# A change to a kernel

A Trainium2 kernel in Tile. Each change is traced through the code before it is run; then its result is given, and at the end why.

## The inputs

From the reference program:

~~~python
D_MODEL = 1024
BATCH = 1
SEQ = 256
DEPTH = 1
DA_HEAD_DIM = 128
DA_HEADS = D_MODEL // (2 * DA_HEAD_DIM)
SW_HEAD_DIM = 64
SW_HEADS = D_MODEL // SW_HEAD_DIM
SW_KV_HEADS = SW_HEADS // 8
WINDOW = 128
Q_BLOCK = 128
N_EXPERTS = 32
TOP_K = 4
D_FF = D_MODEL
SWIGLU_LIMIT = 7.0
SWIGLU_ALPHA = 1.702
MOE_BLOCK = 256
LN_EPS = 1e-5
DEEPNORM_ALPHA = (2.0 * DEPTH) ** 0.25
DEEPNORM_BETA = (8.0 * DEPTH) ** -0.25
NEG_INF = -1e30
DA_QK_COLS = DA_HEADS * 2 * DA_HEAD_DIM
DA_V_COLS = DA_HEADS * 2 * DA_HEAD_DIM
SW_Q_COLS = SW_HEADS * SW_HEAD_DIM
SW_KV_COLS = SW_KV_HEADS * SW_HEAD_DIM
D_IN = 2 * DA_QK_COLS + DA_V_COLS + SW_Q_COLS + 2 * SW_KV_COLS + 2 * D_MODEL
kernel_name = 'hybrid_diffattn_swa_moe_deepnorm'
_drawn_inputs = setup_inputs
def setup_inputs(seed: int = 0) -> dict:
    key = jax.random.key(seed)
    ks = jax.random.split(key, 14)
    f32 = jnp.float32
    x = jax.random.normal(ks[0], (BATCH, SEQ, D_MODEL), f32)
    col_scale = jnp.concatenate([
        jnp.ones((2 * DA_QK_COLS,), f32),
        jnp.full((DA_V_COLS,), DEEPNORM_BETA, f32),
        jnp.ones((SW_Q_COLS + SW_KV_COLS,), f32),
        jnp.full((SW_KV_COLS,), DEEPNORM_BETA, f32),
        jnp.ones((2 * D_MODEL,), f32)])
    w_in = jax.random.normal(ks[1], (DEPTH, D_MODEL, D_IN), f32) * (D_MODEL ** -0.5) * col_scale
    w_o = jax.random.normal(ks[2], (DEPTH, D_MODEL, D_MODEL), f32) * (D_MODEL ** -0.5) * DEEPNORM_BETA
    lambda_qk = jax.random.normal(ks[3], (DEPTH, 4, DA_HEAD_DIM), f32) * 0.1
    subln_g = 1.0 + 0.02 * jax.random.normal(ks[4], (DEPTH, 2 * DA_HEAD_DIM), f32)
    sinks = 0.5 * jax.random.normal(ks[5], (DEPTH, SW_HEADS), f32)
    ln_g = 1.0 + 0.02 * jax.random.normal(ks[6], (DEPTH, 2, D_MODEL), f32)
    ln_b = 0.02 * jax.random.normal(ks[7], (DEPTH, 2, D_MODEL), f32)
    w_router = jax.random.normal(ks[8], (DEPTH, D_MODEL, N_EXPERTS), f32) * (D_MODEL ** -0.5)
    b_router = 0.01 * jax.random.normal(ks[9], (DEPTH, N_EXPERTS), f32)
    w_up = jax.random.normal(ks[10], (DEPTH, N_EXPERTS, D_MODEL, 2 * D_FF), f32) * (D_MODEL ** -0.5) * DEEPNORM_BETA
    b_up = 0.01 * jax.random.normal(ks[11], (DEPTH, N_EXPERTS, 2 * D_FF), f32)
    w_down = jax.random.normal(ks[12], (DEPTH, N_EXPERTS, D_FF, D_MODEL), f32) * (D_FF ** -0.5) * DEEPNORM_BETA
    b_down = 0.01 * jax.random.normal(ks[13], (DEPTH, N_EXPERTS, D_MODEL), f32)
    return {'x': x, 'w_in': w_in, 'w_o': w_o, 'lambda_qk': lambda_qk, 'subln_g': subln_g,
            'sinks': sinks, 'ln_g': ln_g, 'ln_b': ln_b, 'w_router': w_router, 'b_router': b_router,
            'w_up': w_up, 'b_up': b_up, 'w_down': w_down, 'b_down': b_down}
def setup_inputs(seed=0):
    import zlib
    import numpy as np
    out = dict(_drawn_inputs(seed))
    spreads = {}
    factors = {'subln_g': 22.805, 'sinks': 37.13, 'b_router': 7.803, 'b_up': 26.671, 'b_down': 8.0}
    for name, (base, spread) in spreads.items():
        noise = np.random.default_rng([zlib.crc32(name.encode()), seed]).standard_normal(out[name].shape)
        drawn = base * np.exp(spread * noise) if base else spread * noise
        out[name] = jnp.asarray(drawn.astype(out[name].dtype))
    for name, factor in factors.items():
        out[name] = (out[name] * factor).astype(out[name].dtype)
    return out
~~~

## The kernel

This version passes the check below. Parts that the changes do not touch are left out, as marked.

~~~python
import math
from contextlib import ExitStack
import concourse.bass as bass
import concourse.tile as tile
from concourse import mybir
from concourse._compat import with_exitstack
from concourse.masks import make_identity
F32 = mybir.dt.float32
F32R = mybir.dt.float32r
BF = mybir.dt.bfloat16
I32 = mybir.dt.int32
U32 = mybir.dt.uint32
AF = mybir.ActivationFunctionType
OP = mybir.AluOpType
AX = mybir.AxisListType
PSUM = bass.MemoryType.PSUM
ALPHA = 2.0 ** 0.25
EPS = 1e-5
LAM_INIT = 0.8 - 0.6 * math.exp(0.0)
BIG = 1e30
NOT_HERE = 1000.0
def _rows(src, p, offset, row, n):
    return bass.AP(tensor=src.tensor, offset=src.offset + offset, ap=[[row, p], [1, n]])
@with_exitstack
def tile_hybrid(ctx, tc, x, w_in, w_o, lambda_qk, subln_g, sinks, ln_g, ln_b,
                w_router, b_router, w_up, b_up, w_down, b_down, out):
    nc = tc.nc
    D = 1024
    NE = 32
    S = 64
    Q = 32
    NX = (256 - S) // Q
    keep = ctx.enter_context(tc.tile_pool(name="keep", bufs=1, side="left"))
    slots_a = ctx.enter_context(tc.tile_pool(name="slots_a", bufs=1, side="left"))
    ctx.enter_context(tc.manual_schedule())
    def pool(stack, name, side="right", **kw):
        return stack.enter_context(tc.tile_pool(name=name, bufs=1, side=side, reuse_waits="tile", **kw))
    ident = keep.tile([128, 128], F32, name="ident")
    make_identity(nc, ident)
    iota_s = keep.tile([128, S], F32, name="iota_s")
    nc.gpsimd.iota(iota_s, pattern=[[1, S]], base=-int(NOT_HERE), channel_multiplier=0,
                   allow_small_or_imprecise_dtypes=True)
    iota_e = keep.tile([128, NE], F32, name="iota_e")
    nc.gpsimd.iota(iota_e, pattern=[[1, NE]], base=0, channel_multiplier=0, allow_small_or_imprecise_dtypes=True)
    mhalf = keep.tile([128, 8], F32, name="mhalf")
    nc.gpsimd.memset(mhalf, -0.5)
    ones = keep.tile([128, 128], BF, name="ones")
    nc.gpsimd.memset(ones, 1.0)
    bits = keep.tile([1, NE], F32, name="bits")
    tri = keep.tile([128, 128], BF, name="tri")
    hs = keep.tile([128, 2, 3, 8, 128], BF, name="hs")
    rankp = keep.tile([128, 2, NE], F32, name="rankp")
    gmat = keep.tile([128, 2, NE], F32, name="gmat")
    over = keep.tile([1, 4], I32, name="over")
    extra = keep.tile([1, NE], I32, name="extra")
    top = keep.tile([128, 2, 8], F32, name="top")
    idx = keep.tile([128, 2, 8], U32, name="idx")
    count = keep.tile([1, NE], F32, name="count")
    bups = keep.tile([96, 2048], BF, name="bups")
    sel = keep.tile([96, NE], BF, name="sel")
    def rstd_of(dst, var):
        nc.vector.tensor_scalar(dst, var, EPS, None, op0=OP.add)
        nc.gpsimd.tensor_tensor(dst, dst, mhalf[:, :1], OP.pow)
    first = [slots_a.tile([128, 8, D], F32, name=f"w{k}") for k in range(3)]
    ring = [first[1], None, first[2], first[0], None]
    def load(k, parts=None, n=None):
        e, i = divmod(k, 3)
        if e >= NE:
            return
        n = n or (4 if k > 3 * NE - 8 else 2)
        c = 8192 // n
        src = (w_up, e * D * 2048 + i * 8192, 16384) if i < 2 else (w_down, e * D * D, 8192)
        for part in parts or range(n):
            if k == 3 * NE - 1:
                ch, jh = divmod(part, 2)
                cs = slice(ch * 512, (ch + 1) * 512)
                nc.sync.dma_start(out=ring[k % 5][:, 4 * jh:4 * jh + 4, cs],
                                  in_=w_down[0, e].rearrange("(p j) c -> p j c", j=8)[:, 4 * jh:4 * jh + 4, cs])
            else:
                nc.sync.dma_start(out=ring[k % 5].rearrange("p j c -> p (j c)")[:, part * c:(part + 1) * c],
                                  in_=_rows(src[0], 128, src[1] + part * c, src[2], c))
    def weights(e):
        u = [ring[(3 * e + i) % 5].rearrange("p (j a) c -> p j (a c)", a=2) for i in range(2)]
        return u[0], u[1], ring[(3 * e + 2) % 5]
# ... lines 85 to 88 left out
    pp = hpsum.enter_context(tc.tile_pool(name="pp", bufs=2, side="left", space=PSUM, reuse_waits="tile"))
    ps = sc_x.enter_context(tc.tile_pool(name="ps", bufs=4, side="right", space=PSUM, reuse_waits="tile"))
    xn = wk.tile([128, 2, D], F32, name="xn", tag="bigK")
# ... lines 92 to 95 left out
    def load_cols(t, c0, n, a=0):
        nc.sync.dma_start(out=t[:, :, a:a + n], in_=w_in[0, :, c0:c0 + n].rearrange("(j p) c -> p j c", p=128))
# ... lines 98 to 103 left out
    bu = wk.tile([96, 2048], F32, name="bu", tag="bigV")
    for k in range(3):
        nc.sync.dma_start(out=bu[32 * k:32 * k + 32, :], in_=b_up[0])
    lq = wa.tile([128, 4, 128], F32, name="lq", tag="s", bufs=4)
    nc.sync.dma_start(out=lq, in_=_rows(lambda_qk, 128, 0, 0, 512).rearrange("p (a b) -> p a b", a=4))
    sub = wk.tile([128, 256], F32, name="sub")
    nc.sync.dma_start(out=sub, in_=_rows(subln_g, 128, 0, 0, 256))
    sink = wk.tile([128, 16], F32, name="sink")
    nc.sync.dma_start(out=sink, in_=_rows(sinks, 128, 0, 0, 16))
    w_kv = hp.tile([128, 8, 256], F32, name="w_kv", tag="bigO")
# ... lines 114 to 116 left out
    wr = hp.tile([128, 8, NE], F32, name="wr")
    nc.sync.dma_start(out=wr, in_=w_router[0].rearrange("(j p) e -> p j e", p=128))
    br = hp.tile([128, NE], F32, name="br")
    nc.sync.dma_start(out=br, in_=_rows(b_router, 128, 0, 0, NE))
    fold = hp.tile([128, NE], F32, name="fold")
    dist = wk.tile([128, 256], F32, name="dist")
    nc.gpsimd.iota(dist, pattern=[[-1, 256]], base=128, channel_multiplier=1, allow_small_or_imprecise_dtypes=True)
    far = wa.tile([128, 256], F32, name="far", tag="a", bufs=2)
    distw = wk.tile([128, 256], F32, name="distw")
# ... lines 126 to 130 left out
    def cut(src, shape, by):
        hi = hp.tile(shape, F32R, name="hi", bufs=2)
        lo = hp.tile(shape, F32R, name="lo", bufs=2)
        nc.scalar.copy(hi, src)
        by.tensor_sub(lo, src, hi)
        return hi, lo
    def src_of(w, kind, g, by):
        if kind == "t":
            return cut(w[:, :, g * 128:(g + 1) * 128], [128, 8, 128], by)
        ch, jq = g // 4, g % 4
        return cut(w[:, 2 * jq:2 * jq + 2, ch * 512:(ch + 1) * 512], [128, 2, 512], by)
    pieces = []
    made = {}
    def prefetch(i):
        if i < len(pieces) and i not in made:
            made[i] = src_of(*pieces[i])
    def add(w, kind, groups, by):
        i = len(pieces)
        pieces.extend((w, kind, g, by) for g in groups)
        return i
    def proj_t(i):
        hi, lo = made.pop(i)
        p = pp.tile([128, 512], F32, name="pj")
        for n, (a, b) in enumerate(((hi, xh), (hi, xl), (lo, xh))):
            for j in range(8):
                nc.tensor.matmul(p[:, :256], a[:, j, :], b[:, j, :], start=(j == 0 and n == 0),
                                 stop=(j == 7 and n == 2))
        return p[:, :256]
    def proj_n(i, jq, acc):
        hi, lo = made.pop(i)
        for tts in ((0,), (1,)) if jq in (0, 3) else ((0, 1),):
            for n, (a, b) in enumerate(((xh, hi), (xl, hi), (xh, lo))):
                for jj in range(2):
                    j = 2 * jq + jj
                    for tt in tts:
                        nc.tensor.matmul(acc[tt], a[:, j, tt * 128:(tt + 1) * 128], b[:, jj, :],
                                         start=(j == 0 and n == 0), stop=(j == 7 and n == 2))
    at, aT = {}, {}
    def scores_a(h):
        slope = 2.0 ** (-2.0 * (h + 1))
        for qi in (0, 1):
            K = (qi + 1) * 128
            p = ps.tile([128, 2, 256], F32, name="sc")
# ... lines 174 to 176 left out
            s = wa.tile([128, 2, 256], F32, name="s", bufs=4)
            nc.vector.scalar_tensor_tensor(s[:, :, :K], dist[:, None, 256 - K:].to_broadcast([128, 2, K]),
                                           -slope, p[:, :, :K], op0=OP.mult, op1=OP.add)
            st = wa.tile([128, 6], F32, name="st", bufs=4)
            nc.vector.tensor_reduce(st[:, 0:2], s[:, :, :K], AX.X, OP.max, negate=True)
            at[h, qi] = (s, st, K)
    def exp_a(h):
        for qi in (0, 1):
            s, st, K = at[h, qi]
            for c in range(2):
                nc.scalar.activation(s[:, c, :K], s[:, c, :K], AF.Exp, bias=st[:, c:c + 1],
                                     accum_out=st[:, 2 + c:3 + c])
    def mix_a(h):
        for qi in (0, 1):
            s, st, K = at[h, qi]
            nc.vector.reciprocal(st[:, 4:6], st[:, 2:4])
            nc.vector.tensor_scalar(s[:, 1, :K], s[:, 1, :K], st[:, 5:6], lam, op0=OP.mult, op1=OP.mult)
            a = wa.tile([128, 256], F32, name="a", bufs=2)
            nc.vector.scalar_tensor_tensor(a[:, :K], s[:, 0, :K], st[:, 4:5], s[:, 1, :K],
                                           op0=OP.mult, op1=OP.subtract)
            at[h, qi] = a
    def trans_a(h):
        p = pp.tile([128, 4, 128], F32, name="tr")
        nc.tensor.transpose(p[:, 0, :], at[h, 0][:, :128], ident)
        for k in range(2):
            nc.tensor.transpose(p[:, 1 + k, :], at[h, 1][:, k * 128:(k + 1) * 128], ident)
        aT[h] = wa.tile([128, 3, 128], F32, name="aT", bufs=2)
        nc.scalar.copy(aT[h], p[:, :3, :])
    def out_a(h):
        p = ps.tile([128, 2, 256], F32, name="sc")
        hc = slice(h * 256, (h + 1) * 256)
        nc.tensor.matmul(p[:, 0, :], aT[h][:, 0, :], va[:, 0, hc], start=True, stop=True)
        nc.tensor.matmul(p[:, 1, :], aT[h][:, 1, :], va[:, 0, hc], start=True, stop=False)
        nc.tensor.matmul(p[:, 1, :], aT[h][:, 2, :], va[:, 1, hc], start=False, stop=True)
        nc.scalar.copy(oa[:, :, hc], p)
        for qi in range(2):
            j = wa.tile([128, 256], F32, name="junk")
            nc.vector.scalar_tensor_tensor(j, p[:, qi, :], 1.0, oa[:, qi, hc], op0=OP.mult, op1=OP.mult,
                                           accum_out=ss[:, qi, h:h + 1])
    def norm_a():
        nc.vector.tensor_scalar(ss, ss, 1.0 / 256.0, EPS, op0=OP.mult, op1=OP.add)
        nc.gpsimd.tensor_tensor(ss.rearrange("p a b -> p (a b)"), ss.rearrange("p a b -> p (a b)"), mhalf, OP.pow)
    def norm_some(qi, h):
        hc = slice(h * 256, (h + 1) * 256)
        nc.vector.scalar_tensor_tensor(oa[:, qi, hc], oa[:, qi, hc], ss[:, qi, h:h + 1], sub, op0=OP.mult, op1=OP.mult)
# ... lines 222 to 224 left out
    def scores_b(b):
        qi, pr0, npr = batches[b]
        K = (qi + 1) * 128
        sb[b] = wb.tile([128, 2, npr, K], F32, name="sb", bufs=2)
        dd = distw if qi else dist[:, 128:]
        p = [ps.tile([128, npr, K], F32, name="sc") for o in range(2)]
# ... lines 231 to 241 left out
        st = wb.tile([128, 3, 2, npr], F32, name="stb", bufs=2)
# ... lines 243 to 248 left out
    def exp_b(b):
        qi, pr0, npr = batches[b]
        m, sm, es = (stb[b][:, k] for k in range(3))
        for o in range(2):
            for i in range(npr):
                nc.scalar.activation(sb[b][:, o, i, :], sb[b][:, o, i, :], AF.Exp, bias=m[:, o, i:i + 1],
                                     accum_out=sm[:, o, i:i + 1])
        nc.scalar.activation(es, es, AF.Exp)
    def mix_b(b):
        sm, es = stb[b][:, 1], stb[b][:, 2]
        nc.vector.tensor_add(sm, sm, es)
        nc.vector.reciprocal(sm, sm)
        nc.vector.tensor_mul(sb[b], sb[b], sm[:, :, :, None].to_broadcast(list(sb[b].shape)))
    def trans_b(b):
        qi, pr0, npr = batches[b]
        nk = qi + 1
        sbT[b] = wb.tile([128, 2, nk, npr, 128], F32, name="sbT", bufs=2)
        for o in range(2):
            p = pp.tile([128, nk, npr, 128], F32, name="tr")
# ... lines 268 to 274 left out
    def out_b(b):
        qi, pr0, npr = batches[b]
        g = pr0 // 4
        p = ps.tile([128, npr, 128], F32, name="sc")
        for kt in range(qi + 1):
            for o in range(2):
                nc.tensor.matmul(p[o * 64:(o + 1) * 64], vb[:, kt, g * 64:(g + 1) * 64],
                                 sbT[b][:, o, kt], start=(kt == 0), stop=(kt == qi))
        nc.scalar.copy(mT[:, pr0:pr0 + npr, qi * 128:(qi + 1) * 128], p)
    fill = {}
    def at_step(n, f, *a):
        fill.setdefault(n, []).append((f, a))
    def run(n):
        for f, a in fill.pop(n, []):
            f(*a)
# ... lines 290 to 311 left out
    ls = wk.tile([128, 2], F32, name="ls")
    lam = wk.tile([128, 1], F32, name="lam")
# ... lines 314 to 321 left out
    xh = hp.tile([128, 8, 256], F32R, name="xh", tag="xh")
    xl = hp.tile([128, 8, 256], F32R, name="xl", tag="xl")
    for tt in range(2):
        for q in range(2):
            p = pp.tile([128, 4, 128], F32, name="tr")
# ... lines 327 to 334 left out
    qaT = hp.tile([128, 8, 256], F32, name="qaT", tag="bigM")
# ... lines 336 to 344 left out
    kaT = wk.tile([128, 8, 256], F32, name="kaT", tag="bigK")
# ... lines 346 to 361 left out
    kbT = wk.tile([128, 2, 256], F32, name="kbT")
    vb = wk.tile([128, 2, 128], F32, name="vb")
    vbT = wa.tile([128, 256], F32, name="vbT", tag="junk")
# ... lines 365 to 372 left out
    def vb_back():
        p = pp.tile([128, 4, 128], F32, name="tr")
        for tt in range(2):
            nc.tensor.transpose(p[:, tt, :], vbT[:, tt * 128:(tt + 1) * 128], ident)
        nc.scalar.copy(vb, p[:, 0:2, :])
        cut_bu.pop(0)()
    at_step(0, vb_back)
    oa = hp.tile([128, 2, D], F32, name="oa", tag="bigO")
    ss = hp.tile([128, 2, 4], F32, name="ss")
    va = wk.tile([128, 2, D], F32, name="va", tag="bigV")
    def natural(i0, step, evac):
        for ch in range(2):
            acc = [pp.tile([128, 512], F32, name="pj") for _ in range(2)]
            for jq in range(4):
                i = i0 + 4 * ch + jq
                proj_n(i, jq, acc)
                if jq == 3:
                    for tt in range(2):
                        evac(tt, slice(ch * 512, (ch + 1) * 512), acc[tt])
                prefetch(i + 2)
                run(step + 4 * ch + jq)
# ... lines 394 to 397 left out
    qbT = wk.tile([128, 8, 256], F32, name="qbT", tag="bigK")
    mT = hp.tile([128, 8, 256], F32, name="mT", tag="bigM")
# ... lines 400 to 410 left out
    ga = wk.tile([128, 2, D], F32, name="ga", tag="bigV")
# ... lines 412 to 414 left out
    def gate_a(ch):
        cs = slice(ch * 512, (ch + 1) * 512)
        nc.scalar.activation(ga[:, :, cs], ga[:, :, cs], AF.Sigmoid)
        nc.vector.tensor_mul(oa[:, :, cs], oa[:, :, cs], ga[:, :, cs])
    def join(pr):
        p = pp.tile([128, 2, 128], F32, name="tr")
        for tt in range(2):
            nc.tensor.transpose(p[:, tt, :], oa[:, tt, pr * 128:(pr + 1) * 128], ident)
        nc.vector.tensor_mul(mT[:, pr, :], mT[:, pr, :], gb[pr])
        nc.vector.tensor_add(mT[:, pr, :], mT[:, pr, :], p.rearrange("p a b -> p (a b)"))
    for g in range(8):
        p = proj_t(i_gb + g)
        gb[g] = hp.tile([128, 256], F32, name="gbt", bufs=3)
# ... lines 428 to 440 left out
    ring[1] = pool(ctx, "slot_b1", side="left").tile([128, 8, D], F32, name="w3")
    load(1)
    y_pool = ctx.enter_context(tc.tile_pool(name="y_pool", bufs=1, side="right", space=PSUM, reuse_waits="tile"))
    y = [[y_pool.tile([128, 512], F32, name=f"y{tt}{ch}") for ch in range(2)] for tt in range(2)]
    h_t = hp.tile([128, 2, D], F32, name="h_t", tag="xh")
    for tt in range(2):
        nc.sync.dma_start(out=h_t[:, tt, :], in_=x[0, tt * 128:(tt + 1) * 128, :])
    lngb = hp.tile([128, 2, D], F32, name="lngb", tag="xl")
# ... lines 449 to 451 left out
    ident_a = hp.tile([128, 128], F32, name="ident_a")
    nc.gpsimd.tensor_scalar(ident_a, ident, ALPHA, None, op0=OP.mult)
    lg = hp.tile([128, 2, NE], F32, name="lg")
    hereb = hp.tile([128, 2, NE], BF, name="hereb")
    hT = hp.tile([128, 8, 128], F32, name="hT", tag="bigO")
    hst = hp.tile([128, 2, 2, 6], F32, name="hst")
    lT = hp.tile([128, 128], F32, name="lT")
    def project(tt, ch, between=None):
        p = pp.tile([128, 512], F32, name="pj")
        for pr in range(8):
            if between:
                between(pr)
            nc.tensor.matmul(p, mT[:, pr, tt * 128:(tt + 1) * 128], w_out[:, ch, pr, :],
                             start=(pr == 0), stop=(pr == 7))
        cs = slice(ch * 512, (ch + 1) * 512)
        nc.vector.scalar_tensor_tensor(h_t[:, tt, cs], h_t[:, tt, cs], ALPHA, p, op0=OP.mult, op1=OP.add)
        nc.vector.bn_stats(hst[:, tt, ch, :], h_t[:, tt, cs])
    def norm_h(tt):
        mv = hp.tile([128, 3], F32, name="mv", bufs=2)
        nc.vector.bn_aggr(mv[:, 0:2], hst[:, tt])
        rstd_of(mv[:, 2:3], mv[:, 1:2])
        for ch in range(2):
            cs = slice(ch * 512, (ch + 1) * 512)
            nc.vector.scalar_tensor_tensor(h_t[:, tt, cs], h_t[:, tt, cs], mv[:, 0:1], lngb[:, 0, cs],
                                           op0=OP.subtract, op1=OP.mult)
            nc.vector.scalar_tensor_tensor(h_t[:, tt, cs], h_t[:, tt, cs], mv[:, 2:3], lngb[:, 1, cs],
                                           op0=OP.mult, op1=OP.add)
    rests = {}
    def cut_h(tt, k):
        left = rests.get(tt, h_t[:, tt].rearrange("p (i j) -> p j i", j=8))
        if tt not in rests:
            rests[tt] = hp.tile([128, 8, 128], F32, name="res", tag="hi", bufs=2)
        for jh in range(2):
            js = slice(4 * jh, 4 * jh + 4)
            nc.scalar.copy(hs[:, tt, k, js], left[:, js])
        return left
    def left_h(tt, k, left, jh, by):
        js = slice(4 * jh, 4 * jh + 4)
        by.tensor_sub(rests[tt][:, js], left[:, js], hs[:, tt, k, js])
    def turn_h(tt, q):
        p = pp.tile([128, 4, 128], F32, name="tr")
        for j in range(4):
            nc.tensor.transpose(p[:, j, :], h_t[:, tt, (4 * q + j) * 128:(4 * q + j + 1) * 128], ident)
        (nc.vector.tensor_copy, nc.scalar.copy)[q](hT[:, 4 * q:4 * q + 4, :], p)
    def logits(tt):
        p = pp.tile([128, 512], F32, name="pj")
        for j in range(8):
            g = j % 4
            nc.tensor.matmul(p[g * NE:(g + 1) * NE, :128], wr[:, j, :], hT[:, j, :], start=(j < 4), stop=(j >= 4),
                             tile_position=(0, g * NE))
        nc.vector.tensor_copy(lT, p[:, :128])
    def choose(tt):
        p = pp.tile([128, NE], F32, name="tr")
        nc.tensor.matmul(p, lT, fold, start=True, stop=True)
        nc.vector.tensor_add(lg[:, tt, :], p, br)
        nc.vector.max(top[:, tt, :], lg[:, tt, :])
        nc.vector.max_index(idx[:, tt, :], top[:, tt, :], lg[:, tt, :])
        eq = hp.tile([128, 4, NE], F32, name="eq", tag="gbt", bufs=3)
        nc.vector.tensor_tensor(eq, iota_e[:, None, :].to_broadcast([128, 4, NE]),
                                idx[:, tt, 0:4, None].to_broadcast([128, 4, NE]), OP.is_equal)
        with nc.allow_low_precision("sums of four of 0 and 1, at most one of them 1"):
            nc.vector.tensor_reduce(hereb[:, tt], eq.rearrange("p k e -> p e k"), AX.X, OP.add)
    def start_y(tt, chs=(0, 1)):
        for ch in chs:
            nc.tensor.matmul(y[tt][ch], ident_a, h_t[:, tt, ch * 512:(ch + 1) * 512], start=True, stop=False,
                             skip_group_check=True)
    def join_some(pr):
        if 1 <= pr <= 3:
            join(4 + pr)
# ... lines 521 to 548 left out
    prk = pp.tile([128, 2, NE], F32, name="tr")
# ... lines 550 to 553 left out
    pc = pp.tile([128, 512], F32, name="pj")
# ... lines 555 to 559 left out
    def gates():
        gate = mp.tile([128, 2, 4], F32, name="gate")
        gs = mp.tile([128, 2], F32, name="gs")
        eq = mp.tile([128, 2, 4, NE], F32, name="eq", tag="sg")
        nc.vector.tensor_sub(gate, top[:, :, 0:4], top[:, :, 0:1].to_broadcast([128, 2, 4]))
        nc.scalar.activation(gate, gate, AF.Exp)
        for tt in range(2):
            nc.vector.tensor_tensor(eq[:, tt], iota_e[:, None, :].to_broadcast([128, 4, NE]),
                                    idx[:, tt, 0:4, None].to_broadcast([128, 4, NE]), OP.is_equal)
        nc.vector.tensor_reduce(gs, gate, AX.X, OP.add)
        nc.vector.reciprocal(gs, gs)
        nc.vector.tensor_mul(gate, gate, gs[:, :, None].to_broadcast([128, 2, 4]))
        nc.vector.tensor_mul(eq, eq, gate[:, :, :, None].to_broadcast([128, 2, 4, NE]))
        nc.vector.tensor_reduce(gmat, eq.rearrange("p t k e -> p t e k"), AX.X, OP.add)
    def counts():
        cnt = mp.tile([1, 3, NE], F32, name="cnt", tag="sg")
        word = mp.tile([1, 4], F32, name="word")
        c, f, w = (cnt[:, k, :] for k in range(3))
        for k in range(NX):
            nc.vector.tensor_scalar(f if k else c, count, float(S + Q * k), None, op0=OP.is_gt)
            if k < 2:
                nc.vector.tensor_mul(w, f if k else c, bits)
                nc.vector.tensor_reduce(word[:, 2 * k:2 * k + 2], w.rearrange("p (a b) -> p a b", a=2), AX.X, OP.add)
            if k == 1:
                nc.vector.tensor_copy(over, word)
            if k:
                nc.vector.tensor_add(c, c, f)
        nc.vector.tensor_copy(extra, c)
    def add_b_down(bd):
        p = pm.tile([128, 2, 128], F32, name="pb", tag="m")
        for tt in range(2):
            nc.tensor.transpose(p[:NE, tt, :], gmat[:, tt, :], ident)
        gT = mp.tile([NE, 2, 128], F32, name="gT", tag="sg")
        nc.vector.tensor_copy(gT, p[:NE])
        for tt in range(2):
            for ch in range(2):
                nc.tensor.matmul(y[tt][ch], gT[:, tt, :], bd[:NE, ch * 512:(ch + 1) * 512], start=False,
                                 stop=False, skip_group_check=True)
    def place(rk, n):
        ph = mp.tile([128, 2, n], BF, name=f"ph{n}")
        for tt in range(2):
            nc.vector.tensor_scalar(ph[:, tt, :], iota_s[:, :n], rk[:, tt:tt + 1], None, op0=OP.is_equal)
        return ph
    def place_back(pg, e, rk, r, n):
        for tt in range(2):
            nc.gpsimd.tensor_scalar(pg[:, tt], iota_s[:, None, :n].to_broadcast([128, r, n]), rk[:, tt:tt + 1],
                                    gmat[:, tt, e:e + 1], op0=OP.is_equal, op1=OP.mult)
    def gather(ph, n):
        p = pm.tile([128, 8, n], F32, name="p", tag="m")
        for j in range(8):
            for tt in range(2):
                for k in range(3):
                    nc.tensor.matmul(p[:, j, :], hs[:, tt, k, j, :], ph[:, tt, :],
                                     start=(tt == 0 and k == 0), stop=(tt == 1 and k == 2))
        xg = mp.tile([128, 8, n], F32, name="xg", tag="xg")
        nc.scalar.copy(xg, p)
        return xg
    def way_back(pg, pgt=None):
        p = pm.tile([128, 2, 128], F32, name="p2", tag="m")
        for tt in range(2):
            nc.tensor.transpose(p[:, tt, :], pg[:, tt].rearrange("p o s -> p (o s)"), ident)
        pgt = mp.tile([128, 2, 128], F32, name="pgt", tag="pgt") if pgt is None else pgt
        nc.vector.tensor_copy(pgt, p)
        return pgt
    def h_tile(b):
        return pm.tile([128, 128, 2, 2], F32, name=f"h{b}", bufs=1)
    def more_tile():
        return pm.tile([128, 128, 2, 2], F32, name="h2", tag="m")
    def up(e, n, b, h, xg, u, js):
        G = 128 // n
        def cols16(t, q):
            o = 16 // G * q + 4 * b
            return t.rearrange("p (i r) -> p i r", r=16)[:, :, o:o + 4]
        if js[0] == 0:
            for q in range(G):
                nc.tensor.matmul(h[q * n:(q + 1) * n], sel[:, e:e + 1].to_broadcast([96, n]), cols16(bups, q),
                                 start=True, stop=False, tile_position=(0, q * n))
        for j in js:
            for q in range(G):
                nc.tensor.matmul(h[q * n:(q + 1) * n], xg[:, j, :], cols16(u[:, j % 4, :], q),
                                 start=False, stop=(j == 7), tile_position=(0, q * n))
    def swiglu(h, act):
        gt = h[:, :, :, 0].rearrange("p i c -> p c i")
        ut = h[:, :, :, 1].rearrange("p i c -> p c i")
        g = mp.tile([128, 2, 128], F32, name="g", bufs=1)
        sg = mp.tile([128, 2, 128], F32, name="sg")
        u = mp.tile([128, 2, 128], F32, name="u", bufs=1)
        nc.vector.tensor_scalar(g, gt, 7.0, None, op0=OP.min)
        nc.scalar.activation(sg, g, AF.Sigmoid, scale=1.702)
        nc.vector.tensor_scalar(u, ut, 7.0, -7.0, op0=OP.min, op1=OP.max)
        nc.vector.scalar_tensor_tensor(u, u, 1.0, g, op0=OP.add, op1=OP.mult)
        nc.vector.tensor_mul(act, u, sg)
    def trans(act, actT):
        p = pm.tile([128, 2, 128], F32, name="pt", tag="m")
        for c in range(2):
            nc.tensor.transpose(p[:, c, :], act[:, c, :], ident)
        nc.scalar.copy(actT, p)
    def down(d, n, actT):
        G = 128 // n
        w = D // G
        p = pm.tile([128, 512], F32, name="pd", tag="m")
        for k in range(8):
            q, c = divmod(k, 8 // G)
            for o in range(G):
                nc.tensor.matmul(p[o * n:(o + 1) * n, :w], actT[c // 2][:, c % 2, q * n:(q + 1) * n], d[:, k, o * w:(o + 1) * w],
                                 start=(k == 0), stop=(k == 7), tile_position=(0, o * n))
        return p
    def last_down(d, actT, yb):
        for ch in range(2):
            p = [pm.tile([128, 512], F32, name="pd", tag="m"), pm.tile([128, 512], F32, name="pd", tag=f"h{ch}", bufs=1)]
            for k in range(8):
                q, c = divmod(k, 4)
                for o in range(2):
                    cs = slice(ch * 512 + o * 256, ch * 512 + (o + 1) * 256)
                    nc.tensor.matmul(p[o][o * S:(o + 1) * S, :256], actT[c // 2][:, c % 2, q * S:(q + 1) * S], d[:, k, cs],
                                     start=(k == 0), stop=(k == 7), tile_position=(0, o * S))
                if ch == 1 and k == 3:
                    combine(pgt, yb, (0,))
            for o in range(2):
                (nc.vector.tensor_copy, nc.scalar.copy)[o](yb[S:, ch, o * 256:(o + 1) * 256],
                                                           p[o][o * S:(o + 1) * S, :256])
    def combine(pgt, yb, chs=(0, 1), last=False):
        for tt in range(2):
            for o in chs:
                nc.tensor.matmul(y[tt][o], pgt[:, tt, :], yb[:, o, :], start=False, stop=last,
                                 skip_group_check=True)
    def more_up(ph, e, u, act):
        xg = gather(ph, Q)
        h = more_tile()
        for i in range(2):
            up(e, Q, 0, h, xg, u(i), range(4 * i, 4 * i + 4))
        swiglu(h, act)
    def more_down(d, act, actT, pg, pgt, yb):
        trans(act, actT)
        way_back(pg, pgt)
        p = down(d, Q, [actT])
        for o in range(4):
            (nc.vector.tensor_copy, nc.scalar.copy)[o % 2](
                yb[o // 2 * S:o // 2 * S + Q, o % 2 * 256:(o % 2 + 1) * 256], p[o * Q:(o + 1) * Q, :256])
    def more_back(pgt, yb):
        for tt in range(2):
            for o in range(2):
                part = slice(o * S, o * S + Q)
                nc.tensor.matmul(y[tt][o], pgt[part, tt, :], yb[part], start=False, stop=False,
                                 skip_group_check=True, tile_position=(o * S, 0))
    def is_over(e, k=0):
        return tc.If(((words[2 * k + e // 16] >> (e % 16)) & 1) == 1, preferred_fallthrough_block=False)
    ring[4] = pool(ctx, "slot_b2", side="left").tile([128, 8, D], F32, name="w4")
    load(4)
    mp = ctx.enter_context(tc.tile_pool(name="moe", bufs=2, side="left", reuse_waits="tile"))
    pm = ctx.enter_context(tc.tile_pool(name="pm", bufs=2, side="left", space=PSUM, reuse_waits="tile"))
    bd = mp.tile([NE, D], F32, name="bd", bufs=1)
    nc.sync.dma_start(out=bd, in_=b_down[0])
    xg_of, pgt, yb, pg = {}, None, None, None
    xg_of[0] = gather(place(rankp[:, :, 0], S), S)
    counts()
    gates()
    def back_over(e):
        with is_over(e):
            more_back(pgt2, yb2)
    for e in range(NE):
        par = e % 2
        u0, u1, d = weights(e)
        if par == 0:
            pg = mp.tile([128, 2, 2, S], F32, name="pg", tag="pg")
        place_back(pg[:, :, par:par + 1], e, rankp[:, :, e], 1, S)
        ph = place(rankp[:, :, e + 1], S) if e + 1 < NE else None
        rk = mp.tile([128, 2], F32, name="rk")
        nc.vector.tensor_scalar(rk, rankp[:, :, e], float(S if e else S - Q), None, op0=OP.subtract)
        ph2 = place(rk, Q) if e else None
        act = [mp.tile([128, 2, 128], F32, name=f"act{b}", bufs=1) for b in range(2)]
        actT = [mp.tile([128, 2, 128], F32, name=f"actT{b}", bufs=1) for b in range(2)]
        h = [h_tile(0), h_tile(1)]
        for j in range(4):
            for b in range(2):
                up(e, S, b, h[b], xg_of[e], u0, (j,))
            if e == 0 and j % 2:
                load(5, (j // 2,), 2)
        if e == 0:
            words = [nc.values_load(over[:, k:k + 1], skip_runtime_bounds_check_because="a word of 16 flags")
                     for k in range(4)]
        if par == 1:
            pgt = way_back(pg)
        if e > 0:
            with is_over(e):
                xg2 = gather(ph2, Q)
                h2 = more_tile()
                up(e, Q, 0, h2, xg2, u0, range(0, 4))
            load(3 * e + 5)
        if e < NE - 2:
            for b in range(2):
                up(e, S, b, h[b], xg_of[e], u1, range(4, 8))
                swiglu(h[b], act[b])
        else:
            for j in range(4, 8):
                for b in range(2):
                    up(e, S, b, h[b], xg_of[e], u1, (j,))
            for b in range(2):
                swiglu(h[b], act[b])
        if e > 0:
            with is_over(e):
                act2 = mp.tile([128, 2, 128], F32, name="more", bufs=1)
                pg2 = mp.tile([128, 2, 4, Q], F32, name="pg2", tag="pg")
                place_back(pg2, e, rk, 4, Q)
                up(e, Q, 0, h2, xg2, u1, range(4, 8))
                swiglu(h2, act2)
        if e < NE - 1:
            load(3 * e + 6)
            if e == NE - 2:
                tail = ring[3 * NE % 5]
                for k in range(2):
                    nc.sync.dma_start(out=tail[:, k, :], in_=_rows((ln_g, ln_b)[k], 128, D, 0, D))
        if e == 4:
            add_b_down(bd)
        if par == 0 and e > 0:
            combine(pgt, yb)
        if e + 1 < NE:
            xg_of[e + 1] = gather(ph, S)
        for b in range(2):
            trans(act[b], actT[b])
        if e > 1:
            back_over(e - 1)
        if par == 0:
            yb = mp.tile([128, 2, 512], F32, name="yb", bufs=1)
        mine = slice(par * S, (par + 1) * S)
        if e < NE - 1:
            p = down(d, S, actT)
            for o in range(2):
                (nc.vector.tensor_copy, nc.scalar.copy)[o](yb[mine, o, :], p[o * S:(o + 1) * S, :])
        else:
            last_down(d, actT, yb)
        with is_over(e):
            if e == 0:
                act2 = mp.tile([128, 2, 128], F32, name="more", bufs=1)
                pg2 = mp.tile([128, 2, 4, Q], F32, name="pg2", tag="pg")
            actT2 = mp.tile([128, 2, 128], F32, name="moreT", bufs=1)
            yb2 = mp.tile([128, 512], F32, name="yb2", bufs=1)
            pgt2 = mp.tile([128, 2, 128], F32, name="pgt2", tag="pgt")
            df = d.rearrange("p j c -> p (j c)")
            def more():
                return nc.values_load(extra[:, e:e + 1], min_val=1, max_val=NX,
                                      skip_runtime_bounds_check_because="a count of at most 256 tokens")
            def again(i):
                nc.sync.dma_start(out=df, in_=_rows(w_up, 128, e * D * 2048 + i * 8192, 16384, 8192))
                return d.rearrange("p (j a) c -> p j (a c)", a=2)
            if e == 0:
                with tc.For_i(0, more(), 1):
                    nc.vector.tensor_scalar(rk, rk, float(Q), None, op0=OP.subtract)
                    place_back(pg2, e, rk, 4, Q)
                    more_up(place(rk, Q), e, again, act2)
                    nc.sync.dma_start(out=df, in_=_rows(w_down, 128, e * D * D, 8192, 8192))
                    more_down(d, act2, actT2, pg2, pgt2, yb2)
                    more_back(pgt2, yb2)
            else:
                more_down(d, act2, actT2, pg2, pgt2, yb2)
                with is_over(e, 1):
                    with tc.For_i(1, more(), 1):
                        more_back(pgt2, yb2)
                        nc.vector.tensor_scalar(rk, rk, float(Q), None, op0=OP.subtract)
                        place_back(pg2, e, rk, 4, Q)
                        more_up(place(rk, Q), e, again, act2)
                        nc.sync.dma_start(out=df, in_=_rows(w_down, 128, e * D * D, 8192, 8192))
                        more_down(d, act2, actT2, pg2, pgt2, yb2)
                if e == NE - 1:
                    more_back(pgt2, yb2)
        load(3 * e + 7)
    combine(pgt, yb, (1,), last=True)
    ot = tail[:, 4:6, :]
    mv = mp.tile([128, 2, 4], F32, name="mv", bufs=1)
    st = mp.tile([128, 2, 2, 6], F32, name="st", bufs=1)
# ... lines 830 to 845 left out
    for tt, ch, by in ((0, 0, nc.sync), (1, 0, nc.sync), (0, 1, nc.scalar), (1, 1, nc.sync)):
        cs = slice(ch * 512, (ch + 1) * 512)
        by.dma_start(out=out[0, tt * 128:(tt + 1) * 128, cs], in_=ot[:, tt, cs])
_INS = ['x', 'w_in', 'w_o', 'lambda_qk', 'subln_g', 'sinks', 'ln_g', 'ln_b', 'w_router', 'b_router',
        'w_up', 'b_up', 'w_down', 'b_down']
_OUT = (1, 256, 1024)
def kernel(**inputs):
# ... lines 853 to 859 left out
    for name in _INS:
        a = _np.ascontiguousarray(inputs[name])
        arrays[f"in_{name}_dram"] = a
        args.append(nc.dram_tensor(f"in_{name}_dram", a.shape, _mybir.dt.from_np(a.dtype), kind="ExternalInput").ap())
    args.append(nc.dram_tensor("out_0_dram", _OUT, F32, kind="ExternalOutput").ap())
# ... lines 865 to 869 left out
~~~

## The check

Each version is built for the chip and then run in the instruction-level simulator with its race detector on. The run must end, and the outputs must be finite and agree with the reference within bounds. A version can fail by a data race, a semaphore race, a deadlock, NaN or inf, wrong values, a read of memory that it has not written, or a refusal by the build. The simulator fills memory that was never written with NaN and refuses most reads of bytes that still belong to an earlier tile. Tile gives a tile its slot at its first write; tiles of one tag take their slots in the order in which the code first writes them, while other ready work may be reordered; a deadlock over slots is found when the kernel is built. The race detector takes semaphore waits and drains, with what follows from them, as order. Queue order serves between TensorE's matmuls and transposes, except in the row-tile case below; on another engine it does not order a compute instruction's write after an earlier compute instruction's read, whatever the distance. It also counts as data races, when nothing orders them, two engines on one PSUM bank and 32-partition quadrant, reads included; two matmuls from different row tiles of one tiling mode into one bank and quadrant; and two Pool instructions in which different Q7 cores both read or both write the same 16 partitions, the cores being counted from each operand's start partition. A wait on an engine's compute instruction covers its earlier compute instructions. Most reads of SBUF or PSUM bytes last written under another tensor's name are refused, padding included.

## Change 1, to the kernel above

~~~diff
--- before.py
+++ after.py
@@ -51,7 +51,7 @@
     hs = keep.tile([128, 2, 3, 8, 128], BF, name="hs")
     rankp = keep.tile([128, 2, NE], F32, name="rankp")
     gmat = keep.tile([128, 2, NE], F32, name="gmat")
-    over = keep.tile([1, 4], I32, name="over")
+    over = keep.tile([1, 5], I32, name="over")
     extra = keep.tile([1, NE], I32, name="extra")
     top = keep.tile([128, 2, 8], F32, name="top")
     idx = keep.tile([128, 2, 8], U32, name="idx")
@@ -573,14 +573,18 @@
         nc.vector.tensor_reduce(gmat, eq.rearrange("p t k e -> p t e k"), AX.X, OP.add)
     def counts():
         cnt = mp.tile([1, 3, NE], F32, name="cnt", tag="sg")
-        word = mp.tile([1, 4], F32, name="word")
+        word = mp.tile([1, 5], F32, name="word")
         c, f, w = (cnt[:, k, :] for k in range(3))
         for k in range(NX):
             nc.vector.tensor_scalar(f if k else c, count, float(S + Q * k), None, op0=OP.is_gt)
             if k < 2:
                 nc.vector.tensor_mul(w, f if k else c, bits)
                 nc.vector.tensor_reduce(word[:, 2 * k:2 * k + 2], w.rearrange("p (a b) -> p a b", a=2), AX.X, OP.add)
+            if k == 0:
+                nc.vector.tensor_copy(word[:, 4:5], c[:, 0:1])
             if k == 1:
+                nc.vector.tensor_add(word[:, 4:5], word[:, 4:5], word[:, 2:3])
+                nc.vector.tensor_add(word[:, 4:5], word[:, 4:5], word[:, 3:4])
                 nc.vector.tensor_copy(over, word)
             if k:
                 nc.vector.tensor_add(c, c, f)
@@ -714,9 +718,31 @@
     xg_of[0] = gather(place(rankp[:, :, 0], S), S)
     counts()
     gates()
-    def back_over(e):
-        with is_over(e):
-            more_back(pgt2, yb2)
+    def general():
+        d = ring[(3 * LATE + 2) % 5]
+        df = d.rearrange("p j c -> p (j c)")
+        act2 = mp.tile([128, 2, 128], F32, name="more", bufs=1)
+        actT2 = mp.tile([128, 2, 128], F32, name="moreT", bufs=1)
+        yb2 = mp.tile([128, 512], F32, name="yb2", bufs=1)
+        pgt2 = mp.tile([128, 2, 128], F32, name="pgt2", tag="pgt")
+        pg2 = mp.tile([128, 2, 4, Q], F32, name="pg2", tag="pg")
+        rk = mp.tile([128, 2], F32, name="rk")
+        for e in range(NE):
+            def again(i):
+                nc.sync.dma_start(out=df, in_=_rows(w_up, 128, e * D * 2048 + i * 8192, 16384, 8192))
+                return d.rearrange("p (j a) c -> p j (a c)", a=2)
+            with is_over(e, 1 if e else 0):
+                nc.vector.tensor_scalar(rk, rankp[:, :, e], float(S if e else S - Q), None, op0=OP.subtract)
+                n = nc.values_load(extra[:, e:e + 1], min_val=1, max_val=NX,
+                                   skip_runtime_bounds_check_because="a count of at most 256 tokens")
+                with tc.For_i(1 if e else 0, n, 1):
+                    nc.vector.tensor_scalar(rk, rk, float(Q), None, op0=OP.subtract)
+                    place_back(pg2, e, rk, 4, Q)
+                    more_up(place(rk, Q), e, again, act2)
+                    nc.sync.dma_start(out=df, in_=_rows(w_down, 128, e * D * D, 8192, 8192))
+                    more_down(d, act2, actT2, pg2, pgt2, yb2)
+                    more_back(pgt2, yb2)
+    LATE = 27
     for e in range(NE):
         par = e % 2
         u0, u1, d = weights(e)
@@ -724,9 +750,6 @@
             pg = mp.tile([128, 2, 2, S], F32, name="pg", tag="pg")
         place_back(pg[:, :, par:par + 1], e, rankp[:, :, e], 1, S)
         ph = place(rankp[:, :, e + 1], S) if e + 1 < NE else None
-        rk = mp.tile([128, 2], F32, name="rk")
-        nc.vector.tensor_scalar(rk, rankp[:, :, e], float(S if e else S - Q), None, op0=OP.subtract)
-        ph2 = place(rk, Q) if e else None
         act = [mp.tile([128, 2, 128], F32, name=f"act{b}", bufs=1) for b in range(2)]
         actT = [mp.tile([128, 2, 128], F32, name=f"actT{b}", bufs=1) for b in range(2)]
         h = [h_tile(0), h_tile(1)]
@@ -737,15 +760,9 @@
                 load(5, (j // 2,), 2)
         if e == 0:
             words = [nc.values_load(over[:, k:k + 1], skip_runtime_bounds_check_because="a word of 16 flags")
-                     for k in range(4)]
+                     for k in range(5)]
         if par == 1:
             pgt = way_back(pg)
-        if e > 0:
-            with is_over(e):
-                xg2 = gather(ph2, Q)
-                h2 = more_tile()
-                up(e, Q, 0, h2, xg2, u0, range(0, 4))
-            load(3 * e + 5)
         if e < NE - 2:
             for b in range(2):
                 up(e, S, b, h[b], xg_of[e], u1, range(4, 8))
@@ -760,9 +777,15 @@
             with is_over(e):
                 act2 = mp.tile([128, 2, 128], F32, name="more", bufs=1)
                 pg2 = mp.tile([128, 2, 4, Q], F32, name="pg2", tag="pg")
+                rk = mp.tile([128, 2], F32, name="rk")
+                nc.vector.tensor_scalar(rk, rankp[:, :, e], float(S), None, op0=OP.subtract)
+                xg2 = gather(place(rk, Q), Q)
                 place_back(pg2, e, rk, 4, Q)
-                up(e, Q, 0, h2, xg2, u1, range(4, 8))
+                h2 = more_tile()
+                for i, u in enumerate((u0, u1)):
+                    up(e, Q, 0, h2, xg2, u, range(4 * i, 4 * i + 4))
                 swiglu(h2, act2)
+            load(3 * e + 5)
         if e < NE - 1:
             load(3 * e + 6)
             if e == NE - 2:
@@ -777,8 +800,6 @@
             xg_of[e + 1] = gather(ph, S)
         for b in range(2):
             trans(act[b], actT[b])
-        if e > 1:
-            back_over(e - 1)
         if par == 0:
             yb = mp.tile([128, 2, 512], F32, name="yb", bufs=1)
         mine = slice(par * S, (par + 1) * S)
@@ -788,40 +809,16 @@
                 (nc.vector.tensor_copy, nc.scalar.copy)[o](yb[mine, o, :], p[o * S:(o + 1) * S, :])
         else:
             last_down(d, actT, yb)
-        with is_over(e):
-            if e == 0:
-                act2 = mp.tile([128, 2, 128], F32, name="more", bufs=1)
-                pg2 = mp.tile([128, 2, 4, Q], F32, name="pg2", tag="pg")
-            actT2 = mp.tile([128, 2, 128], F32, name="moreT", bufs=1)
-            yb2 = mp.tile([128, 512], F32, name="yb2", bufs=1)
-            pgt2 = mp.tile([128, 2, 128], F32, name="pgt2", tag="pgt")
-            df = d.rearrange("p j c -> p (j c)")
-            def more():
-                return nc.values_load(extra[:, e:e + 1], min_val=1, max_val=NX,
-                                      skip_runtime_bounds_check_because="a count of at most 256 tokens")
-            def again(i):
-                nc.sync.dma_start(out=df, in_=_rows(w_up, 128, e * D * 2048 + i * 8192, 16384, 8192))
-                return d.rearrange("p (j a) c -> p j (a c)", a=2)
-            if e == 0:
-                with tc.For_i(0, more(), 1):
-                    nc.vector.tensor_scalar(rk, rk, float(Q), None, op0=OP.subtract)
-                    place_back(pg2, e, rk, 4, Q)
-                    more_up(place(rk, Q), e, again, act2)
-                    nc.sync.dma_start(out=df, in_=_rows(w_down, 128, e * D * D, 8192, 8192))
-                    more_down(d, act2, actT2, pg2, pgt2, yb2)
-                    more_back(pgt2, yb2)
-            else:
+        if e > 0:
+            with is_over(e):
+                actT2 = mp.tile([128, 2, 128], F32, name="moreT", bufs=1)
+                yb2 = mp.tile([128, 512], F32, name="yb2", bufs=1)
+                pgt2 = mp.tile([128, 2, 128], F32, name="pgt2", tag="pgt")
                 more_down(d, act2, actT2, pg2, pgt2, yb2)
-                with is_over(e, 1):
-                    with tc.For_i(1, more(), 1):
-                        more_back(pgt2, yb2)
-                        nc.vector.tensor_scalar(rk, rk, float(Q), None, op0=OP.subtract)
-                        place_back(pg2, e, rk, 4, Q)
-                        more_up(place(rk, Q), e, again, act2)
-                        nc.sync.dma_start(out=df, in_=_rows(w_down, 128, e * D * D, 8192, 8192))
-                        more_down(d, act2, actT2, pg2, pgt2, yb2)
-                if e == NE - 1:
-                    more_back(pgt2, yb2)
+                more_back(pgt2, yb2)
+        if e == LATE:
+            with tc.If(words[4] > 0, preferred_fallthrough_block=False):
+                general()
         load(3 * e + 7)
     combine(pgt, yb, (1,), last=True)
     ot = tail[:, 4:6, :]
~~~

### Trace

1. The hunks in order.
- `over` grows from [1, 4] to [1, 5] I32 in `keep`.
- `counts`: `word` grows to [1, 5]; column 4 gets a copy of `c[:, 0:1]` and two adds before `tensor_copy(over, word)`.
- `back_over` goes; `general()` arrives, with tiles of tags more, moreT, yb2, pgt, pg, rk, the slot `ring[(3 * LATE + 2) % 5]`, and 32 `is_over` blocks with a `For_i` each.
- The top-level `rk` and `ph2` go.
- `words` loads five values.
- The first `is_over(e)` block and its `load(3 * e + 5)` go.
- The second block now makes `rk`, `xg2`, `h2` and runs both `up` halves; `load(3 * e + 5)` follows it.
- The call `back_over(e - 1)` goes.
- The last block runs `more_down` and `more_back` at once for e > 0; `general()` is called under `words[4] > 0` at e = 27.

2. Is `word[:, 4:5]` written before it is read? At k = 0 `c` is written by the `is_gt` against 64, then copied. At k = 1 the reduce writes `word[:, 2:4]`, then the two adds read columns 2, 3 and 4. `c` is first altered by `if k: tensor_add(c, c, f)`, after the copy. `words[4]` is therefore positive when expert 0 has more than 64 tokens or any expert has more than 96. If `bits` weights 16 flags per word, the sum is at most 1 + 2 × 65535 = 131071, below 2^24 and exact in fp32. The writes of `bits` and `count` are in left-out lines of the kernel body. All five columns of `over` are written by one copy, all operands in SBUF on partition 0.

3. Is the overflow path run? There are 256 × 4 = 1024 assignments over 32 experts, a mean of 32. `b_router` has a spread of about 0.078 against logits of spread about 1. A count above 64 is then improbable, and above 96 more so. The likely run skips every conditional block; the build still has to accept them, so both are traced.

4. Ring arithmetic after moving the load. Chunk k sits in `ring[k % 5]`; expert e uses 3e, 3e+1, 3e+2. `load(3 * e + 5)` overwrites the slot of `u0`, `load(3 * e + 6)` that of `u1`, `load(3 * e + 7)` that of `d`. For e = 1: u0 is ring[3], and load(8) writes ring[3]. It now stands after the block that reads `u0` and `u1`, so the overflow `up` sees expert 1's weights. Chunk 8 is `d` of expert 2, read one trip later. For e = 15: load(50) writes ring[0], u0 is 45 % 5 = 0, and chunk 50 is `d` of expert 16. For e = 30: load(95) writes ring[0], with n = 4 since 95 > 88, and is `d` of expert 31. For e = 31: load(98) returns, as 98 // 3 = 32. At e = 0 the unchanged `load(5, (j // 2,), 2)` covers chunk 5. No chunk is lost.

5. The tail at e = 30: `tail = ring[96 % 5]` is ring[1], which is u1 of expert 30 (91 % 5 = 1). Its DMAs come after the overflow block, and load(96) returns without writing. The reads of u1 precede the write in the code, and Tile draws the dependency on that tile.

6. The slot that `general()` borrows: (81 + 2) % 5 = 3, the `d` of expert 27. `down` and the overflow `more_down` of expert 27 come earlier in the code. `load(88)` follows the block and writes ring[88 % 5 = 3], the u1 of expert 29. Expert 28 uses chunks 84, 85, 86 in ring[4], ring[0], ring[1], untouched. `LATE` is assigned before the call, and `again` is used within the trip that defines it.

7. Index coverage. For e > 0 the main loop takes ranks 0 to 63, then `rk = rankp - 64` takes 64 to 95. In `general`, with 130 tokens: `extra` counts 130 > 64, 96, 128, so n = 3; trips 1 and 2 set rk to rank − 96 and rank − 128, covering 96 to 159. For e = 0, rk starts at rank − 32; the first trip gives rank − 64, under flag word 0 bit 0, which `word[:, 4:5]` includes. Experts 28 to 31 are handled early, which needs `rankp`, `gmat`, `hs`, `bups` and `sel`, all in `keep`. `more_back` adds into `y` with `start=False`, and the order of addends matters only in rounding.

8. Can tag "pgt" (two slots) deadlock? `pgt` from odd e lives until `combine` in trip e+1. At e = 27 the pgt of trip 25 was last read by `combine` in trip 26. The pgt of 27 holds one slot; `pgt2` of the overflow block takes the other and is now finished inside its block by `more_back`; `general`'s `pgt2` follows it. Never more than two are live. At e = 31, `pgt` lives to the final `combine` beside one `pgt2`.

9. Tag "pg" (two slots). At even e, `pg` lives until `way_back` in e+1, and `pg2` lives from the first block to `more_down`: two live. At e = 27 `pg` is released by `way_back(pg)`, the loop's `pg2` by `more_down`, so `general`'s `pg2` finds a slot. The single-slot tags more, moreT and yb2 are last read in the block before `general`.

10. Tags "xg" and "m". `xg_of[e]` is last read by the main `up` on u1, now before `xg2` is made; `xg2` ends in the block; `xg_of[e + 1]` comes after. In `general`, `xg_of[28]` holds one slot and `more_up`'s `xg` the other, each finished before the next. In PSUM, gather's `p` is copied out before `h2` is written, and `h2` no longer lives across blocks, so "m" pressure falls. `h2` is 128 × 2 × 2 × 4 = 2048 bytes, one bank; `up` starts each quadrant with `start=True` when `js[0] == 0`.

11. New sharing: `rk`, `act2`, `pg2` in `general` are made in the outer block and first written inside the nested block for e = 0, which can be skipped. Each nested block writes before it reads: `rk` by the subtract from `rankp`, `pg2` by `place_back`, `act2` by `swiglu`, `actT2`, `pgt2` and `yb2` by `more_down`. `more_back` reads only the rows `more_down` wrote, 0 to 31 and 64 to 95. How the builder places a slot whose first write lies in a nested conditional, the Trainium skill does not say.

12. Removed waits. `back_over` deferred two row-tile matmul groups; they now follow the copies into `yb2`, row tile 0 into `y[tt][0]` and row tile 64 into `y[tt][1]`, separate tiles and so separate banks. Space grows by 4 bytes in two padded tiles, and no tag is new.

13. Weighing. No traced step reaches a fault: the ring, the indices and the slot counts close. The remaining risk is a build refusal or slot deadlock over tiles shared among the 32 nested blocks, which the printed lines do not show. The riskiest new access is the DMA into `df` (ring[3]) in `general`, closed by its place after `down(d, S, actT)` and before `load(3 * e + 7)`. The forecast is a pass.

Verdict before the run: it passes the check (chance of passing: 77 in 100).

### Result

The version deadlocked.

~~~text
DeadlockException: Deadlock detected!
Tile xg_12103 (needed by I-12010, BassTileConditionalBlock from kernel.py::820) is waiting for a slot of tag 'xg' (without tag= or offset=, a tile's tag is its name) of pool 'moe' (bufs=2); only 1 of that tag's slots is held (by xg_11908), but this control-flow block can't start until as many are free as its body uses.
If the tiles on a line above must be live at the same time, raise bufs= for their tag or give some of them another tag.
  line 862, in kernel: with _tile.TileContext(nc) as tc:
~~~

## Trying a fix

The message says that the conditional block at line 820 needs slots of tag 'xg' (bufs=2) while xg_11908 holds one. By the hunk numbers, line 820 is `with tc.If(words[4] > 0, ...)`, the block around `general()`. In trip 27 `xg_of[e + 1] = gather(ph, S)` comes before it and is read in trip 28, so that tile, in all likelihood xg_11908, spans the block. Inside, `more_up` calls `gather` for each of 32 experts, making 32 separate 'xg' tiles, so the body uses both slots. The added call to `general()` set this off; step 10 counted one tile at a time, not the body's whole demand. A repair must bring that demand to one slot. One 'xg' tile made in `general`, like its `act2` and `pgt2`, does so and leaves the gather for expert 28 in place.

~~~diff
--- before.py
+++ after.py
@@ -609,5 +609,5 @@
             nc.gpsimd.tensor_scalar(pg[:, tt], iota_s[:, None, :n].to_broadcast([128, r, n]), rk[:, tt:tt + 1],
                                     gmat[:, tt, e:e + 1], op0=OP.is_equal, op1=OP.mult)
-    def gather(ph, n):
+    def gather(ph, n, xg=None):
         p = pm.tile([128, 8, n], F32, name="p", tag="m")
         for j in range(8):
@@ -616,5 +616,5 @@
                     nc.tensor.matmul(p[:, j, :], hs[:, tt, k, j, :], ph[:, tt, :],
                                      start=(tt == 0 and k == 0), stop=(tt == 1 and k == 2))
-        xg = mp.tile([128, 8, n], F32, name="xg", tag="xg")
+        xg = mp.tile([128, 8, n], F32, name="xg", tag="xg") if xg is None else xg
         nc.scalar.copy(xg, p)
         return xg
@@ -688,6 +688,6 @@
                 nc.tensor.matmul(y[tt][o], pgt[:, tt, :], yb[:, o, :], start=False, stop=last,
                                  skip_group_check=True)
-    def more_up(ph, e, u, act):
-        xg = gather(ph, Q)
+    def more_up(ph, e, u, act, xg):
+        gather(ph, Q, xg)
         h = more_tile()
         for i in range(2):
@@ -728,4 +728,5 @@
         pg2 = mp.tile([128, 2, 4, Q], F32, name="pg2", tag="pg")
         rk = mp.tile([128, 2], F32, name="rk")
+        xg2 = mp.tile([128, 8, Q], F32, name="xg", tag="xg")
         for e in range(NE):
             def again(i):
@@ -739,5 +740,5 @@
                     nc.vector.tensor_scalar(rk, rk, float(Q), None, op0=OP.subtract)
                     place_back(pg2, e, rk, 4, Q)
-                    more_up(place(rk, Q), e, again, act2)
+                    more_up(place(rk, Q), e, again, act2, xg2)
                     nc.sync.dma_start(out=df, in_=_rows(w_down, 128, e * D * D, 8192, 8192))
                     more_down(d, act2, actT2, pg2, pgt2, yb2)
~~~

The block now asks for one 'xg' slot beside the tile of expert 28, two in all. Every trip writes the shared tile with `nc.scalar.copy` before `up` reads it, and no space is added. The other two-slot tag with a tile live across the block is 'pgt', where `general` already makes a single tile; 'm', 'sg' and 'ph32' have no holder across it. The risk is a fault hidden so far, such as a refusal over tiles shared by sibling nested blocks or over registers. A pass is more likely than not. Chance of passing: 73 in 100.

The patched version passed the check.

The run confirms that the block can start with one 'xg' slot free beside the tile for expert 28, and that the builder accepts one tile shared by the sibling nested blocks. It likely skipped `general()`, so its values stay untested; how many tokens each expert gets is not printed. The patch cures the fault for the check, giving up only the alternation of slots inside `general()`. The demand did not have to fall to one slot, as was said before the run: the message also names another tag, and making `xg_of[28]` after `general()` would leave both slots free for the block. None of these was run.

## Why change 1 failed

The rule comes from the message: for a tag of which its own tiles hold no slot yet, a control-flow block cannot start until as many slots are free as its body uses. The body of a `tc.If` is scheduled as one unit, and its demand is checked as a whole at the start of the block. Before the change each outer `is_over(e)` block held at most one `gather`, so one free slot was enough beside `xg_of[e]` or `xg_of[e + 1]`. The failure arises while the kernel is built, whatever `words[4]` holds.

On a chip. The build stops while the instructions are being ordered, so no program exists and nothing reaches a chip.

The trace in hindsight. Step 10 went wrong: "In `general`, `xg_of[28]` holds one slot and `more_up`'s `xg` the other, each finished before the next." It saw the slot held across the block, then let the tiles inside take turns on the one left, as in straight-line code.

The printed code gives the count: `for e in range(NE)` in `general()` traces `gather` 32 times under one `tc.If`, against at most one per outer block before. That rise, beside a tile read after the block, should have stayed open. How the builder counts a body's demand appears only in the message.

Step 11 doubted the tiles made once in `general()`, a pattern that the patched version keeps and extends to `xg2`. Step 13 did name a slot deadlock as a remaining risk, but laid it to tiles shared among the nested blocks, where the fault lay in tiles that were not shared. Its "the slot counts close" was false for tag "xg". The ring and index counts of steps 4 to 7 hold.

To carry over. When a change gathers several helper calls under one `tc.If`, count per tag the tiles that the whole body uses, nested blocks included, but never more than `bufs`, and compare with `bufs` minus the slots held by other tiles used after the block. A tag with no slot held across the block passes this count however many tiles the body makes, as 'ph32' shows in the patched version. With another slot of the tag held across the block, two or more tiles inside against one free slot is a suspected deadlock at build time, even if the block never runs.
